# A change to a kernel

A Trainium2 kernel in raw Bass. Each change is traced through the code before it is run; then its result is given, and at the end why.

## The inputs

From the reference program:

~~~python
D_MODEL = 1024
BATCH = 1
SEQ = 256
DEPTH = 2
N_MIXERS = 2
N_SB_LAYERS = (DEPTH + 1) // 2
N_MLA_LAYERS = DEPTH // 2
Q_BLOCK = 128
EPS = 1e-6
SB_HEADS = 16
SB_HEAD_DIM = D_MODEL // SB_HEADS
MLA_HEADS = 16
MLA_Q_LORA = 256
MLA_KV_LORA = 128
MLA_NOPE_DIM = 64
MLA_ROPE_DIM = 32
MLA_V_DIM = 64
ROPE_THETA = 10000.0
D_FF = 2816
FFN_RESIDUAL_WEIGHT = 0.5
N_NORMS_PER_LAYER = 6
N_A_LAYERS = DEPTH // 2
N_B_LAYERS = DEPTH - N_A_LAYERS
M_HEADS = 4
M_DV = D_MODEL // M_HEADS
M_DK = M_DV // 2
M_CHUNK = 64
GATE_CAP = 15.0
M_QK_W = M_HEADS * M_DK
M_V_W = M_HEADS * M_DV
M_IN_COLS = 2 * M_QK_W + 2 * M_V_W + 2 * M_HEADS
M_SPLITS = [M_QK_W, 2 * M_QK_W, 2 * M_QK_W + M_V_W, 2 * M_QK_W + 2 * M_V_W, 2 * M_QK_W + 2 * M_V_W + M_HEADS]
A_HEAD_DIM = 64
A_Q_HEADS = D_MODEL // A_HEAD_DIM
A_KV_HEADS = 4
A_GROUP = A_Q_HEADS // A_KV_HEADS
WINDOW = 128
ROPE_DIM = A_HEAD_DIM // 4
ROPE_THETA_2 = 500000.0
D_FF_2 = 4 * D_MODEL
PLE_DIM = 256
LN_EPS = 1e-5
def setup_inputs(seed=0):
    out = dict(first_inputs(seed))
    for name, value in second_inputs(seed + 1).items():
        if name != "x":
            out[name + "_2"] = value
    return out
def setup_inputs(seed=0):
    import zlib
    import numpy as np
    out = dict(_drawn_inputs(seed))
    spreads = {}
    factors = {'a_b_igate_2': 64.0,
     'a_head_norm_g_2': 36.907,
     'kv_b_2': 8.0,
     'b_b_q_2': 50.167,
     'b_sinks_2': 8.0,
     'b_b_o_2': 4.262,
     'ple_b_gate_2': 8.0}
    for name, (base, spread) in spreads.items():
        noise = np.random.default_rng([zlib.crc32(name.encode()), seed]).standard_normal(out[name].shape)
        drawn = base * np.exp(spread * noise) if base else spread * noise
        out[name] = __import__('jax').numpy.asarray(drawn.astype(out[name].dtype))
    for name, factor in factors.items():
        out[name] = (out[name] * factor).astype(out[name].dtype)
    return out
~~~

## The kernel

This version passes the check below. Parts that the changes do not touch are left out, as marked.

~~~python
from contextlib import ExitStack
import numpy as np
import concourse.bass as bass
from concourse import mybir
F32 = mybir.dt.float32
F32R = mybir.dt.float32r
I32 = mybir.dt.int32
ALU = mybir.AluOpType
ACT = mybir.ActivationFunctionType
AX = mybir.AxisListType
P = 128
S = 256
T = S // P
D = 1024
KD = D // P
BANK = 512
RAW = 2
RING = 4
UNIT = 2048
GW = 256
FF = 2816
FG = FF // GW
FF2 = 4096
MG = FF2 // GW
EPS = 1e-6
LN_EPS = 1e-5
HEADS = 16
HD = 64
PAIRS = HEADS // 2
QB = 3 * P
NG = 12 * KD + 3
# ... lines 32 to 38 stand in the diff
M_DK = 128
M_DV = 256
# ... lines 41 to 47 left out
STAGE_UNITS = {"ffn": 3 * FG, "sb": 16, "mla": 9, "mlstm": 17, "swa": 10, "mlp": 2 * MG, "ple": 5}
# ... lines 49 to 52 left out
        self.eng, self.sem, self.n = eng, sem, 0
    def link(self, ins):
        self.n += 1
        ins.then_inc(self.sem, 1)
        self.eng.wait_ge(self.sem, self.n)
    def count(self, ins):
        self.n += 1
        ins.then_inc(self.sem, 1)
def inverse_frequencies(theta, width):
    return (np.float32(theta) ** (-(np.arange(0, width, 2, dtype=np.float32) / np.float32(width)))).astype(np.float32)
def build(nc, a, out):
    ctx = ExitStack()
    with ctx:
        def sb(name, shape, dt=F32):
            return ctx.enter_context(nc.sbuf_tensor(name, shape, dt))
        def sem(name):
            return ctx.enter_context(nc.semaphore(name))
        x = sb("x_rows", [P, T, D])
        xn = sb("scratch_rows", [P, T, D])
        xTh = sb("turned_high", [P, KD, S], F32R)
        xTl = sb("turned_low", [P, KD, S], F32R)
        raw = sb("weights_raw", [P, RAW, UNIT])
        whi = sb("weights_high", [P, RING, UNIT], F32R)
        wlo = sb("weights_low", [P, RING, UNIT], F32R)
# ... lines 77 to 79 left out
        vec = sb("row_vectors", [P, 3, D])
        gain_rows = sb("gain_rows", [NG, P])
        gain_cols = sb("gain_columns", [P, NG])
        ident = sb("identity", [P, P])
# ... lines 84 to 86 left out
        work = sb("work", [P, 13312])
# ... lines 88 to 91 left out
        causal = sb("causal_bias", [P, QB])
        window = sb("window_bias", [P, QB])
# ... lines 94 to 105 left out
        acc = ctx.enter_context(nc.psum_tensor("acc", [P, T, D], F32))
        wk = ctx.enter_context(nc.psum_tensor("wk", [P, 4, BANK], F32))
# ... lines 108 to 110 left out
        unit_done = sem("unit_done")
        x_loaded = [sem(f"x_loaded_{t}") for t in range(T)]
        result = sem("result_ready")
# ... lines 114 to 125 left out
        mix_turned = sem("mixed_turned")
        mix_high = sem("mixed_turned_high")
# ... lines 128 to 137 left out
        dve_chain = sem("dve_chain")
# ... lines 139 to 150 left out
        mixed = sem("mixed")
# ... lines 152 to 161 left out
        def quarter_units(w):
            return w.rearrange("(h k p) (c n) -> h c p k n", p=P, k=4, n=BANK)
# ... lines 164 to 175 left out
        plan, at = [], 0
# ... lines 177 to 180 left out
        def slot(tensor, u, k):
            return tensor[:, u % tensor.shape[1], :].rearrange("p (k n) -> p k n", k=k)
        NARROW = {}
        for name, U, _ in plan:
# ... lines 185 to 204 left out
        mla_qT = work[0:MLA_W, 3072:7168].rearrange("p (h s) -> p h s", s=S)
        mla_kT = work[0:MLA_W, 7168:11264].rearrange("p (h s) -> p h s", s=S)
        mla_v = work[:, 11264:13312].rearrange("p (t d) -> p t d", t=T)
        swa_q = work[:, 0:2048].rearrange("p (t h w) -> p t h w", t=T, h=HEADS)
        swa_kv = work[:, 2048:3072].rearrange("p (t n) -> p t n", t=T)
        swa_qT = work[0:HD, 3072:7168].rearrange("p (h s) -> p h s", s=S)
        swa_kT = work[0:HD, 7168:8192].rearrange("p (h s) -> p h s", s=S)
# ... lines 212 to 232 left out
        sin2 = trig[:, 32:48].rearrange("p (t n) -> p t n", t=T)
        cos1 = trig[:, 48:80].rearrange("p (t n) -> p t n", t=T)
        cos2 = trig[:, 80:96].rearrange("p (t n) -> p t n", t=T)
        NMAX, SUMS, RECIP, SINKX, SMALL = range(5)
# ... lines 237 to 243 stand in the diff
        ple_rows = work[:, 12800:13312].rearrange("p (t n) -> p t n", t=T)
        def rope(E, order, rows, sin, cos, n, at, tiles=range(T)):
            heads = rows.shape[2]
            shape = [P, T, heads, n]
            size = T * heads * n
            prods = [work[:, at + j * size:at + (j + 1) * size]
                     .rearrange("p (t h n) -> p t h n", t=T, h=heads) for j in range(4)]
            x1, x2 = rows[:, :, :, 0:n], rows[:, :, :, n:2 * n]
            for t in tiles:
                c = cos[:, t, :].unsqueeze(1).broadcast_to([P, heads, n])
                s_ = sin[:, t, :].unsqueeze(1).broadcast_to([P, heads, n])
                for dst, src, by in ((0, x1, c), (1, x2, s_), (2, x2, c), (3, x1, s_)):
                    last = E.tensor_tensor(prods[dst][:, t], src[:, t], by, ALU.mult)
                    if not (t == tiles[-1] and dst == 3):
                        order.count(last)
            order.link(last)
            for t in tiles:
                last = E.tensor_tensor(x1[:, t], prods[0][:, t], prods[1][:, t], ALU.subtract)
                order.count(last)
                last = E.tensor_tensor(x2[:, t], prods[2][:, t], prods[3][:, t], ALU.add)
# ... lines 264 to 269 stand in the diff
        def _(sp):
            def load(u, src, k, n):
                if u >= RAW:
                    sp.wait_ge(unit_ready, u - RAW + 1)
                sp.dma_start(slot(raw, u, k)[:, :, 0:n], src).then_inc(landed[u % RAW], 16)
# ... lines 275 to 283 left out
            def mlp(U, l):
# ... lines 285 to 288 left out
                for r in (MG - 2, MG - 1):
                    load(mlp_down_unit(U, r), mlp_down[l][r], 2, D)
            def quarters(U, w, col=0, halves=2):
                w = quarter_units(w[:, col:col + halves * BANK])
# ... lines 293 to 298 stand in the diff
                    load(U + j, w[j], 8, GW)
            for t in range(T):
                sp.dma_start(x[:, t, :], x_d[:, t, :]).then_inc(x_loaded[t], 16)
            sp.dma_start(gain_rows[0:12 * KD, :], g.rearrange("l n (k p) -> (l n k) p", p=P)).then_inc(gains_loaded, 16)
            sp.dma_start(gain_rows[12 * KD:12 * KD + 2, :],
                         a["mla_q_norm"].rearrange("l (k p) -> (l k) p", p=P)).then_inc(gains_loaded, 16)
            sp.dma_start(gain_rows[12 * KD + 2:NG, :], a["mla_kv_norm"]).then_inc(gains_loaded, 16)
# ... lines 306 to 308 left out
            for s, (name, U, n) in enumerate(plan):
# ... lines 310 to 316 left out
                if name == "mla":
                    w_in, w_uq, w_ukv = a["mla_w_in"][0], a["mla_w_uq"][0], a["mla_w_ukv"][0]
                    for h in range(2):
                        load(U + h, w_in[h * BANK:(h + 1) * BANK, :].rearrange("(k p) n -> p k n", p=P), 4, MLA_IN)
                    w_uq = w_uq.rearrange("(k p) n -> p k n", p=P)
# ... lines 322 to 328 stand in the diff
                    load(U + 4, w_in[:, 3 * D:3 * D + 2 * M_HEADS].rearrange("(k p) n -> p k n", p=P), 8, 2 * M_HEADS)
                    quarters(U + 5, w_in, D)
                    columns(U + 9, w_in, 0, 4)
                    quarters(U + 13, a["a_w_out_2"][0])
# ... lines 333 to 339 stand in the diff
                    sp.dma_start(ple_rows, a["p_2"][n].rearrange("b (t p) n -> p (b t) n", p=P)).then_inc(p_loaded, 16)
                    quarters(U, a["ple_w_gate_2"][n])
                    load(U + 4, row_units(a["ple_w_proj_2"][n])[0], 2, D)
# ... lines 343 to 349 left out
        def _(pool):
# ... lines 351 to 379 left out
                               a[b][0].partition_broadcast(P)).then_inc(ml["bias_loaded"], 16)
# ... lines 381 to 395 stand in the diff
                order.count(nc.gpsimd.memset(ml_bound, 0.0))
                order.link(nc.gpsimd.memset(ml_select, 0.0))
# ... lines 398 to 408 left out
            def swa_stage():
                pool.wait_ge(trig_ready, 1)
                pool.wait_ge(swa_s["rows_kept_v"], 1)
# ... lines 412 to 426 stand in the diff
                    pool.dma_start(vec[:, n % 3, 0:v.shape[0]], v.partition_broadcast(P)).then_inc(vec_loaded[n % 3], 16)
# ... lines 428 to 435 left out
            order = Chain(pool, pool_order)
# ... lines 437 to 450 left out
        def _(pe):
            def wait_unit(u):
                pe.wait_ge(unit_ready, u + 1)
# ... lines 454 to 457 left out
                return nc.tensor.matmul(dst, ll, rh, start=False, stop=last)
# ... lines 459 to 471 stand in the diff
                    dst = wk[:, k // 2, t * S + (k % 2) * P:t * S + (k % 2 + 1) * P]
# ... lines 473 to 548 left out
            def row_tile(u, dst, k0, t, n):
                wh, wl = slot(whi, u, 4), slot(wlo, u, 4)
                r = slice(t * P, (t + 1) * P)
                for k in range(4):
                    wait_turned(k0 + k, t)
                    mm = product(dst, (xTh[:, k0 + k, r], xTl[:, k0 + k, r]), (wh[:, k, 0:n], wl[:, k, 0:n]),
                                 k0 + k == 0, k0 + k == KD - 1)
                return mm
            def row_product(U, dst, halves=2, n=BANK, last=False, turn_second=None):
                for c in range(halves):
                    u = U + 2 * c
                    if c == 0 and turn_second is not None:
                        open_rows(u, lambda j, t: row_tile(u + j, dst(t, 0), 4 * j, t, n), turn_second)
                    elif last and c == halves - 1:
                        for t in range(T):
                            for h in range(2):
                                if t == 0:
                                    wait_unit(u + h)
                                mm = row_tile(u + h, dst(t, c), 4 * h, t, n)
                                if t == T - 1:
                                    mm.then_inc(unit_done, 1)
                            if t == 0:
                                mm.then_inc(result, 1)
                    else:
                        for h in range(2):
                            wait_unit(u + h)
# ... lines 575 to 580 stand in the diff
                    group_down(ffn_units(U, r + 1)[2], r % 2, r == 0)
# ... lines 582 to 614 left out
            def sb_stage(U, turn_second):
# ... lines 616 to 646 left out
                for step in range(HEADS + 5):
# ... lines 648 to 651 left out
                    if 0 <= step - 3 < HEADS:
                        tails(step - 3)
                    if step >= 5:
# ... lines 655 to 667 stand in the diff
                    pe.wait_ge(sm["probs_ready"], h + 1)
                    if h >= 2:
                        pe.wait_ge(sm["probs_kept"], h - 1)
                    for b in range(3):
                        mm = nc.tensor.transpose(wk[:, 2 + h % 2, b * P:(b + 1) * P], hid[:, h % 3, b * P:(b + 1) * P],
                                                 ident[:, :])
# ... lines 674 to 679 stand in the diff
                    nc.tensor.matmul(acc[:, 1, c], p[:, P:S], v(h, 0), start=True, stop=False)
# ... lines 681 to 692 stand in the diff
                    kept = (f - 4) // 2 + 1
                    pe.wait_ge(sm["fill_a" if f % 2 == 0 else "fill_v"], kept)
            def mla_stage(U, turn_second):
# ... lines 696 to 733 left out
                wh, wl = whi[:, u % RING, :], wlo[:, u % RING, :]
                for j in range(PAIRS):
                    f = 2 + j
                    fill_free(mla_s, f)
                    for e in range(2):
                        c = slice((2 * j + e) * P, (2 * j + e + 1) * P)
# ... lines 740 to 761 stand in the diff
                    fill_free(sm, f)
                    for e in range(2):
                        for t in range(T):
                            mm = nc.tensor.transpose(wk[0:width, (f + shift) % 4, e * S + t * P:e * S + (t + 1) * P],
                                                     rows[:, t, 2 * j + e, :], ident[:, :])
                    mm.then_inc(sm["fill_ready"], 1)
            def mlstm_stage(U, turn_second):
# ... lines 769 to 771 left out
                wh, wl = slot(whi, u, 8), slot(wlo, u, 8)
# ... lines 773 to 823 left out
                pe.wait_ge(ml["v_kept"], 1)
                for h in range(M_HEADS):
                    outputs(h)
            def swa_stage(U, turn_second):
                pe.wait_ge(ple_s["times"], 1)
# ... lines 829 to 846 stand in the diff
                wait_unit(u)
                wh, wl = slot(whi, u, 2), slot(wlo, u, 2)
# ... lines 849 to 866 left out
            for s, (name, U, n) in enumerate(plan):
# ... lines 868 to 872 left out
                def between(s=s, m=m):
                    if plan[s + 1][0] == "mlstm":
                        turn(m + 1, x, lambda t: (x_ready, T * (s + 1) - 1 + t), 0)
# ... lines 876 to 890 left out
                if name == "mlstm":
                    mlstm_stage(U, turn_second)
                if name == "swa":
# ... lines 894 to 900 stand in the diff
        @block.scalar
        def _(act):
            chain = Chain(act, act_chain)
            A = nc.scalar.activation
# ... lines 905 to 910 left out
            def split_to(u):
                while next_unit[0] < min(u, TOTAL):
                    split(next_unit[0])
                    next_unit[0] += 1
            def root_mean_square(src, t, at, half=False):
# ... lines 916 to 918 left out
                A(stat[:, at + 2:at + 3], stat[:, at:at + 1], ACT.Sqrt, scale=(4.0 if half else 1.0) / D,
                  bias=eps[:, 1:2] if half else eps[:, 0:1]).then_inc(std_ready, 1)
            def keep_turned(m, gain, t):
                r = slice(t * P, (t + 1) * P)
                for b in range(KD // 2):
                    act.wait_ge(turned, KD * m + 4 * t + b + 1)
                    if gain is None:
                        A(xTh[:, 2 * b:2 * b + 2, r], wk[:, b, t * S:(t + 1) * S].rearrange("p (k s) -> p k s", k=2),
                          ACT.Copy).then_inc(turned_high, 1)
                    else:
                        for k in (2 * b, 2 * b + 1):
# ... lines 930 to 939 stand in the diff
                    root_mean_square(x[:, t, :], t, 4 + t)
# ... lines 941 to 1050 left out
            def pair_high(j):
                act.wait_ge(sbs["out_ready"], 2 * j + 2)
                A(xTh[:, j, :], acc[:, j % 2, 0:S], ACT.Copy).then_inc(sbs["out_high"], 1)
            def keep_fills(sm, fills, first, dst, width, shift=0):
                for f in fills:
                    if f % 2 == 0:
                        act.wait_ge(sm["fill_ready"], f - first + 1)
# ... lines 1058 to 1064 stand in the diff
                        act.wait_ge(sm["out_ready"], h - 1)
                    A(probs_T[:, h % 2, :], wk[:, 2 + h % 2, 0:QB], ACT.Copy).then_inc(sm["probs_kept"], 1)
                act.preload_act_table_set("natural_log_exp_and_others")
                for h in range(HEADS):
                    act.wait_ge(sm["max_ready"], h + 1)
                    for t, c in ((0, slice(0, P)), (1, slice(P, QB))):
                        e, at = hid[:, h % 3, c], 2 * h + t
                        ins = A(e, e, ACT.Exp, bias=att_stat[:, NMAX, at:at + 1], accum_out=att_stat[:, SUMS, at:at + 1])
# ... lines 1073 to 1084 stand in the diff
                        chain.count(A(xn[:, t, at:at + width], acc[:, t, at:at + width], ACT.Square,
                                      accum_out=stat[:, 16 + 2 * t + j:17 + 2 * t + j]))
                    act.wait_ge(act_chain, chain.n)
                    for j, width in enumerate((Q_LORA, KV_LORA)):
                        A(stat[:, 20 + 2 * t + j:21 + 2 * t + j], stat[:, 16 + 2 * t + j:17 + 2 * t + j], ACT.Sqrt,
                          scale=1.0 / width, bias=eps[:, 0:1]).then_inc(mla_s["squares"], 1)
                def keep_c(t):
                    r = slice(t * P, (t + 1) * P)
                    act.wait_ge(mla_s["c_turned"], t + 1)
                    for k, src in enumerate((wk[:, 0, t * P:(t + 1) * P], wk[:, 0, S + t * P:S + (t + 1) * P], wk[:, 1, r])):
                        ins = A(xTh[:, k, r], src, ACT.Copy, scale=gain_cols[:, 96 + k:97 + k])
                        if k:
                            ins.then_inc(mla_s["c_high"], 1)
                squares(0)
                split_to(U + 4)
                keep_c(0)
                squares(1)
                keep_c(1)
                act.wait_ge(mla_s["q_rows"], 1)
# ... lines 1104 to 1112 stand in the diff
                for t in range(T):
                    A(ml_gate[:, t, :], acc[:, t, :], ACT.Sigmoid).then_inc(ml["o_kept"], 1)
                split_to(U + 9)
                act.wait_ge(ml["biased"], 1)
                A(ml_small[:, 0:16], ml_small[:, 0:16], ACT.Tanh, scale=1.0 / GATE_CAP).then_inc(ml["tanh"], 1)
# ... lines 1118 to 1125 left out
                for h in range(M_HEADS):
                    act.wait_ge(ml["bounded"], h + 1)
                    A(ml_decay[:, h, :], ml_decay[:, h, :], ACT.Exp).then_inc(ml["decay_ready"], 1)
                split_to(U + 14)
                for j in range(2):
                    act.wait_ge(unit_done, U + 10 + j)
                    A(ml_q[:, 2 * j:2 * j + 2, :].rearrange("p h s -> p (h s)"), wk[:, 1 + j, :], ACT.Copy,
                      scale=M_DK ** -0.5).then_inc(ml["q_kept"], 1)
                    split_to(U + 15)
# ... lines 1135 to 1145 stand in the diff
            before = None
            for s, (name, U, n) in enumerate(plan + [(None, TOTAL, 0)]):
                scaled = name in ("ffn", "sb", "mla")
# ... lines 1149 to 1167 left out
                    ffn(U, hidden, opened)
                    hidden, opened = hidden + FG, opened + 1
# ... lines 1170 to 1187 stand in the diff
        def _(dve):
            chain = Chain(dve, dve_chain)
# ... lines 1190 to 1194 left out
            def split_to(u):
                while next_unit[0] < min(u, TOTAL):
                    split(next_unit[0])
                    next_unit[0] += 1
            def keep_turned(m, gain, t):
                r = slice(t * P, (t + 1) * P)
                for b in range(KD // 2):
                    dve.wait_ge(turned_high, KD * m + 4 * t + b + 1)
                    if gain is None:
                        V.tensor_tensor(xTl[:, 2 * b:2 * b + 2, r], wk[:, b, t * S:(t + 1) * S].rearrange("p (k s) -> p k s", k=2),
                                        xTh[:, 2 * b:2 * b + 2, r].bitcast(F32), ALU.subtract).then_inc(turned_kept, 1)
                    else:
                        for k in (2 * b, 2 * b + 1):
                            ins = V.scalar_tensor_tensor(xTl[:, k, r], wk[:, b, t * S + (k % 2) * P:t * S + (k % 2 + 1) * P],
# ... lines 1209 to 1218 stand in the diff
            def wait_std():
                stds[0] += 1
# ... lines 1221 to 1350 left out
            def keep_fills(sm, fills, first, dst, width, shift=0):
                for f in fills:
                    if f % 2:
                        dve.wait_ge(sm["fill_ready"], f - first + 1)
# ... lines 1355 to 1361 stand in the diff
                        dve.wait_ge(sm["probs_turned"], h - 2)
                    e = hid[:, h % 3, 0:QB]
                    chain.link(V.scalar_tensor_tensor(e, wk[:, h % 2, 0:QB], scale, bias[:, :], ALU.mult, ALU.add))
                    both = att_stat[:, NMAX, 2 * h:2 * h + 2]
                    ins = V.tensor_reduce(both[:, 0:1], e[:, 0:P], AX.X, ALU.max, negate=True)
                    if sink:
                        chain.count(ins)
                    ins = V.tensor_reduce(both[:, 1:2], e[:, P:QB], AX.X, ALU.max, negate=True)
# ... lines 1370 to 1380 left out
                def outputs(c):
                    dve.wait_ge(sm["out_ready"], 8 * c + 8)
                    n = slice(HEADS * c, HEADS * c + HEADS)
                    if sink:
                        dve.wait_ge(sm["sink_exp"], c + 1)
# ... lines 1386 to 1388 left out
                    for t in range(T):
# ... lines 1390 to 1404 stand in the diff
                    dve.wait_ge(mla_s["squares"], 2 * t + 2)
                    chain.link(V.reciprocal(stat[:, 28 + 2 * t:30 + 2 * t], stat[:, 20 + 2 * t:22 + 2 * t]))
# ... lines 1407 to 1421 left out
                    V.tensor_copy(mla_kT[NOPE:MLA_W, 0, r], wk[NOPE:MLA_W, 1, S + t * P:S + (t + 1) * P]).then_inc(mla_s["c_kept"], 1)
# ... lines 1423 to 1429 left out
                V.tensor_copy(work[:, 0:D], acc[:, 0, :]).then_inc(mla_s["rows_kept_v"], 1)
                split_to(U + 5)
                dve.wait_ge(unit_done, U + 4)
                V.tensor_copy(work[:, 1536 + D:1536 + D + BANK], wk[:, 3, :]).then_inc(mla_s["fill_v"], 1)
                V.tensor_copy(work[:, 1536:1536 + D], acc[:, 1, :]).then_inc(mla_s["rows_kept_v"], 1)
                keep_fills(mla_s, range(2, 6), 2, mla_kT, NOPE, 2)
                dve.wait_ge(mla_s["fill_v"], 1)
# ... lines 1437 to 1450 stand in the diff
                dve.wait_ge(unit_done, U + 5)
                V.tensor_tensor(ml_pre, wk[:, 0, 0:16].rearrange("p (t n) -> p t n", t=T),
                                gate_bias[:, :].unsqueeze(1).broadcast_to([P, T, 8]), ALU.add).then_inc(ml["biased"], 1)
# ... lines 1454 to 1523 left out
                for t in range(T):
                    for h in range(M_HEADS):
                        c, j = slice(h * M_DV, (h + 1) * M_DV), T * h + t
# ... lines 1527 to 1554 stand in the diff
                if bias is not None:
                    for t in range(T):
                        chain.link(V.scalar_tensor_tensor(x[:, t, :], x[:, t, :], ALPHA, vec[:, bias % 3, :], ALU.mult, ALU.add))
                def add(t):
# ... lines 1559 to 1561 left out
                def normalize(t):
                    row = x[:, t, :]
                    halves = stat[:, 40 + 12 * t:52 + 12 * t]
# ... lines 1565 to 1636 left out
            for s, (name, U, n) in enumerate(plan + [(None, TOTAL, 0)]):
# ... lines 1638 to 1667 left out
                if name == "swa":
                    swa_stage(U, outs, nv)
# ... lines 1670 to 1676 stand in the diff
    import numpy as _np
# ... lines 1678 to 1688 left out
~~~

## The check

Each version is built for the chip and then run in the instruction-level simulator with its race detector on. The run must end, and the outputs must be finite and agree with the reference within bounds. A version can fail by a data race, a semaphore race, a deadlock, NaN or inf, wrong values, a read of memory that it has not written, or a refusal by the build. The simulator fills memory that was never written with NaN and refuses most reads of bytes that still belong to an earlier tile.

## Change 1, to the kernel above

~~~diff
--- before.py
+++ after.py
@@ -32,7 +32,6 @@
 Q_LORA, KV_LORA, ROPE, NOPE = 256, 128, 32, 64
 MLA_IN = Q_LORA + KV_LORA + ROPE
 MLA_W = NOPE + ROPE
-MLA_COPIES = (1, 4), (4, 16)
 KV_HEADS = 4
 ROPE2 = 16
 M_HEADS = 4
@@ -237,7 +236,7 @@
         ATT = ("rows_kept_v", "roped", "roped_v", "k_copied", "fill_ready", "fill_a", "fill_v", "v_kept", "scores_ready",
                "max_ready", "probs_ready", "probs_turned", "probs_kept", "out_ready", "sum_read", "sink_exp",
                "squares", "c_rows", "c_turned", "c_high", "c_kept")
-        mla_s = {n: sem("mla_" + n) for n in ATT + ("in_ready", "q_rows")}
+        mla_s = {n: sem("mla_" + n) for n in ATT + ("in_ready", "q_rows", "v_first")}
         swa_s = {n: sem("swa_" + n) for n in ATT}
         p_loaded = sem("ple_rows_loaded")
         ple_s = {n: sem("ple_" + n) for n in ("turned", "high", "kept", "biased", "gate", "projected", "times")}
@@ -264,6 +263,9 @@
                 if t < tiles[-1]:
                     order.count(last)
             return last
+        MIXED_AT = {"mla": 0, "mlstm": 2 * T, "swa": 3 * T}
+        def mix_bank(name, b):
+            return wk[:, b, :] if name == "mlstm" else acc[:, b, 0:BANK] if b < 2 else wk[:, b - 2, :]
         def diagonal(ap):
             return ap.rearrange("p (b n) -> p b n", n=P)[:, 0:3:2, :]
         @block.sync
@@ -293,6 +295,11 @@
                 for c in range(halves):
                     for h in range(2):
                         load(U + 2 * c + h, w[h, c], 4, BANK)
+            def by_rows(U, w):
+                w = quarter_units(w)
+                for h in range(2):
+                    for c in range(2):
+                        load(U + 2 * h + c, w[h, c], 4, BANK)
             def columns(U, w, col, n):
                 w = col_units(w[:, col:col + n * GW])
                 for j in range(n):
@@ -322,7 +329,7 @@
                     load(U + 2, w_uq[:, :, 0:D], 2, D)
                     load(U + 3, w_uq[:, :, D:D + BANK], 2, BANK)
                     load(U + 4, w_ukv.rearrange("(k p) n -> p k n", p=P), 1, UNIT)
-                    quarters(U + 5, a["mla_w_out"][0])
+                    by_rows(U + 5, a["mla_w_out"][0])
                 if name == "mlstm":
                     w_in = a["a_w_in_2"][0]
                     quarters(U, w_in, 2 * D)
@@ -333,7 +340,7 @@
                 if name == "swa":
                     quarters(U, a["kv_w_2"], 0, 1)
                     quarters(U + 2, a["b_w_q_2"][0])
-                    quarters(U + 6, a["b_w_o_2"][0])
+                    by_rows(U + 6, a["b_w_o_2"][0])
                 if name == "ple":
                     if s > 1:
                         sp.wait_ge(x_ready, T * (s - 1))
@@ -381,15 +388,12 @@
             pool.dma_start(sinks[:, :], a["b_sinks_2"][0].partition_broadcast(P)).then_inc(sinks_loaded, 16)
             def mla_stage():
                 pool.wait_ge(trig_ready, 1)
+                pool.wait_ge(mla_s["c_kept"], 8)
+                pool.dma_start(mla_kT[NOPE:MLA_W, 1:HEADS, :],
+                               mla_kT[NOPE:MLA_W, 0:1, :].broadcast_to([ROPE, HEADS - 1, S])).then_inc(mla_s["k_copied"], 16)
                 pool.wait_ge(mla_s["fill_a"], 1)
                 pool.wait_ge(mla_s["rows_kept_v"], 1)
                 rope(nc.gpsimd, order, mla_q[:, :, :, NOPE:MLA_W], sin1, cos1, ROPE // 2, 3072, [0]).then_inc(mla_s["roped"], 1)
-                pool.wait_ge(mla_s["roped"], 1)
-                pool.wait_ge(mla_s["c_kept"], 8)
-                for h, end in MLA_COPIES:
-                    nc.gpsimd.tensor_copy(mla_kT[NOPE:MLA_W, h:end, :],
-                                          mla_kT[NOPE:MLA_W, 0:1, :].broadcast_to([ROPE, end - h, S]),
-                                          ).then_inc(mla_s["k_copied"], 1)
             def mlstm_stage(s, nv):
                 if s:
                     pool.wait_ge(x_ready, T * s)
@@ -412,15 +416,15 @@
                 k = swa_kv[:, :, 0:KV_HEADS * HD].rearrange("p t (h w) -> p t h w", w=HD)
                 rope(nc.gpsimd, order, k[:, :, :, 0:ROPE2], sin2, cos2, ROPE2 // 2, 8192).then_inc(swa_s["roped"], 1)
                 pool.wait_ge(swa_s["roped"], 1)
-                pool.wait_ge(swa_s["rows_kept_v"], 2)
-                rope(nc.gpsimd, order, swa_q[:, :, :, 0:ROPE2], sin2, cos2, ROPE2 // 2, 8192, [0]).then_inc(swa_s["roped"], 1)
+                pool.wait_ge(swa_s["rows_kept_v"], 3)
+                rope(nc.gpsimd, order, swa_q[:, :, 8:HEADS, 0:ROPE2], sin2, cos2, ROPE2 // 2, 8192).then_inc(swa_s["roped"], 1)
             def vectors(upto):
                 while sent[0] < min(upto, len(VECTORS)):
                     n = sent[0]
                     if n >= 3:
                         _, s, j = VECTORS[n - 3]
                         if STAGES[s] == "swa" and j < 2:
-                            pool.wait_ge(*((swa_s["rows_kept_v"], 1), (swa_s["roped_v"], 1))[j])
+                            pool.wait_ge(swa_s["rows_kept_v"], (1, 3)[j])
                         else:
                             pool.wait_ge(x_ready, T * (s + 1))
                     v = VECTORS[n][0]
@@ -459,13 +463,22 @@
             fresh, mix_fresh = [None] * T, [None]
             def turn_mixed(o):
                 for t in range(T):
-                    pe.wait_ge(mixed, T * o + t + 1)
+                    pe.wait_ge(mixed, MIXED_AT["mlstm"] + t + 1)
                     for k in range(KD):
                         mm = nc.tensor.transpose(wk[:, k // 2, (k % 2) * S + t * P:(k % 2) * S + (t + 1) * P],
                                                  xn[:, t, k * P:(k + 1) * P], ident[:, :])
                         if t == T - 1 and k % 2:
                             mm.then_inc(mix_turned, 1)
                 mix_fresh[0] = o
+            def turn_half(name, c):
+                for t in range(T):
+                    pe.wait_ge(mixed, MIXED_AT[name] + T * c + t + 1)
+                    for k in range(4 * c, 4 * c + 4):
+                        at = (k % 2) * S + t * P
+                        mm = nc.tensor.transpose(mix_bank(name, k // 2)[:, at:at + P], xn[:, t, k * P:(k + 1) * P],
+                                                 ident[:, :])
+                        if t == T - 1 and k % 2:
+                            mm.then_inc(mix_turned, 1)
             def turn(m, src, ready, t, scaled=False):
                 pe.wait_ge(*ready(t))
                 for k in range(KD):
@@ -575,6 +588,24 @@
                             for t in range(T):
                                 mm = row_tile(u + h, dst(t, c), 4 * h, t, n)
                             mm.then_inc(unit_done, 1)
+            def out_product(U, name, o):
+                mix_fresh[0] = o
+                for c in range(2):
+                    wait_unit(U + c)
+                    for t in range(T):
+                        mm = row_tile(U + c, acc[:, t, c * BANK:(c + 1) * BANK], 0, t, BANK)
+                    mm.then_inc(unit_done, 1)
+                    if c == 0:
+                        turn_half(name, 1)
+                for t in range(T):
+                    for c in range(2):
+                        if t == 0:
+                            wait_unit(U + 2 + c)
+                        mm = row_tile(U + 2 + c, acc[:, t, c * BANK:(c + 1) * BANK], 4, t, BANK)
+                        if t == T - 1:
+                            mm.then_inc(unit_done, 1)
+                    if t == 0:
+                        mm.then_inc(result, 1)
             def ffn(U, H, turn_second, between):
                 def down(r):
                     pe.wait_ge(hidden_ready, H + r + 1)
@@ -655,13 +686,26 @@
                         values(step - 5)
                 pe.wait_ge(sbs["out_kept"], PAIRS)
                 row_product(U + 12, lambda t, c: acc[:, t, c * BANK:(c + 1) * BANK], last=True)
-            def attention(sm, qT, kT, v):
+            def attention(name, sm, qT, kT, v, between):
+                late = name == "swa"
+                def turn_late(i):
+                    if i == 0:
+                        pe.wait_ge(sm["roped"], 2)
+                    for b in range(2):
+                        if i:
+                            pe.wait_ge(sm["fill_v" if b else "fill_a"], 4)
+                        for e in range(2):
+                            for t in range(T):
+                                at = BANK + e * S + t * P
+                                mm = nc.tensor.transpose(acc[0:HD, b, at:at + P], swa_q[:, t, 8 + 4 * i + 2 * b + e, :],
+                                                         ident[:, :])
+                        mm.then_inc(sm["fill_ready"], 1)
                 def scores(h):
                     s = wk[:, h % 2, :]
                     if h >= 2:
                         pe.wait_ge(sm["max_ready"], h - 1)
-                    if sm is mla_s and h == MLA_COPIES[1][0]:
-                        pe.wait_ge(sm["k_copied"], 2)
+                    if late and h >= 8 and h % 2 == 0:
+                        pe.wait_ge(sm["fill_v" if h % 4 else "fill_a"], 4 + (h >= 12))
                     nc.tensor.matmul(s[:, 0:P], qT[:, h, 0:P], kT(h)[:, 0:P], start=True, stop=True)
                     nc.tensor.matmul(s[:, P:QB], qT[:, h, P:S], kT(h), start=True, stop=True).then_inc(sm["scores_ready"], 1)
                 def turn_probs(h):
@@ -674,6 +718,11 @@
                     mm.then_inc(sm["probs_turned"], 1)
                 def values(h):
                     pe.wait_ge(sm["probs_kept"], h + 1)
+                    if name == "mla" and h == 0:
+                        pe.wait_ge(sm["v_kept"], 2)
+                    if late and h == 8:
+                        pe.wait_ge(sm["fill_a"], 5)
+                        pe.wait_ge(sm["fill_v"], 5)
                     c = slice(h * HD, (h + 1) * HD)
                     p = probs_T[:, h % 2, :]
                     nc.tensor.matmul(acc[:, 0, c], p[:, 0:P], v(h, 0), start=True, stop=True)
@@ -681,12 +730,17 @@
                     nc.tensor.matmul(acc[:, 1, c], p[:, S:QB], v(h, 1), start=False, stop=True).then_inc(sm["out_ready"], 1)
                 scores(0)
                 scores(1)
+                between()
                 for h in range(HEADS):
                     if h + 2 < HEADS:
                         scores(h + 2)
                     turn_probs(h)
                     if h:
                         values(h - 1)
+                    if late and h in (4, 5):
+                        turn_late(h - 4)
+                    if h == HEADS - 3:
+                        turn_half(name, 0)
                 values(HEADS - 1)
             def fill_free(sm, f):
                 if f >= 4:
@@ -740,22 +794,24 @@
                         mm = product(wk[:, (f + 2) % 4, e * S:(e + 1) * S], (wh[:, c], wl[:, c]), (xTh[:, 2, :], xTl[:, 2, :]), True, True)
                     mm.then_inc(mla_s["fill_ready"], 1)
                 pe.wait_ge(mla_s["rows_kept_v"], 2)
-                wh, wl = slot(whi, u, HEADS), slot(wlo, u, HEADS)
-                for t in range(T):
+                def v_tile(t):
+                    wh, wl = slot(whi, u, HEADS), slot(wlo, u, HEADS)
                     r = slice(t * P, (t + 1) * P)
                     for c in range(2):
                         h = slice(8 * c, 8 * c + 8)
                         mm = product(acc[:, t, c * BANK:(c + 1) * BANK], (xTh[:, 2, r], xTl[:, 2, r]),
                                      (wh[:, h, NOPE:P], wl[:, h, NOPE:P]), True, True)
-                mm.then_inc(unit_done, 1)
+                    return mm
+                v_tile(0).then_inc(mla_s["v_first"], 1)
                 pe.wait_ge(mla_s["roped"], 1)
                 pe.wait_ge(mla_s["roped_v"], 1)
                 turn_heads(mla_s, 10, mla_q, HEADS, MLA_W, 2)
                 pe.wait_ge(mla_s["fill_a"], 9)
                 pe.wait_ge(mla_s["fill_v"], 9)
-                pe.wait_ge(mla_s["k_copied"], 1)
-                pe.wait_ge(mla_s["v_kept"], 1)
-                attention(mla_s, mla_qT, lambda h: mla_kT[:, h, :], lambda h, t: mla_v[:, t, h * HD:(h + 1) * HD])
+                pe.wait_ge(mla_s["k_copied"], 16)
+                def between():
+                    v_tile(1).then_inc(unit_done, 1)
+                attention("mla", mla_s, mla_qT, lambda h: mla_kT[:, h, :], lambda h, t: mla_v[:, t, h * HD:(h + 1) * HD], between)
             def turn_heads(sm, f0, rows, heads, width, shift=0):
                 for j in range(heads // 2):
                     f = f0 + j
@@ -829,18 +885,25 @@
                 row_product(U, lambda t, c: acc[:, t, BANK:D], halves=1, turn_second=turn_second)
                 row_product(U + 2, lambda t, c: acc[:, t, 0:BANK], halves=1)
                 pe.wait_ge(swa_s["rows_kept_v"], 1)
-                row_product(U + 4, lambda t, c: acc[:, t, BANK:D], halves=1)
+                def second_half(h, t):
+                    return row_tile(U + 4 + h, acc[:, t, BANK:D], 4 * h, t, BANK)
                 k = swa_kv[:, :, 0:KV_HEADS * HD].rearrange("p t (h w) -> p t h w", w=HD)
+                wait_unit(U + 4)
+                second_half(0, 0)
                 pe.wait_ge(swa_s["roped"], 1)
                 turn_heads(swa_s, 0, k, KV_HEADS, HD, 2)
-                pe.wait_ge(swa_s["roped"], 2)
+                second_half(0, 1).then_inc(unit_done, 1)
                 pe.wait_ge(swa_s["roped_v"], 1)
-                turn_heads(swa_s, 2, swa_q, HEADS, HD, 2)
-                pe.wait_ge(swa_s["fill_a"], 5)
-                pe.wait_ge(swa_s["fill_v"], 5)
+                turn_heads(swa_s, 2, swa_q, 8, HD, 2)
+                wait_unit(U + 5)
+                second_half(1, 0)
+                pe.wait_ge(swa_s["fill_a"], 3)
+                pe.wait_ge(swa_s["fill_v"], 3)
+                def between():
+                    second_half(1, 1).then_inc(unit_done, 1)
                 group = HEADS // KV_HEADS
-                attention(swa_s, swa_qT, lambda h: swa_kT[:, h // group, :],
-                          lambda h, t: swa_kv[:, t, (KV_HEADS + h // group) * HD:(KV_HEADS + h // group + 1) * HD])
+                attention("swa", swa_s, swa_qT, lambda h: swa_kT[:, h // group, :],
+                          lambda h, t: swa_kv[:, t, (KV_HEADS + h // group) * HD:(KV_HEADS + h // group + 1) * HD], between)
             def ple_stage(U, n, turn_second):
                 row_product(U, lambda t, c: acc[:, t, c * BANK:(c + 1) * BANK], last=True, turn_second=turn_second)
                 u = U + 4
@@ -894,7 +957,10 @@
                     swa_stage(U, turn_second)
                 if name == "ple":
                     ple_stage(U, n, turn_second)
-                if name in ("mla", "mlstm", "swa"):
+                if name in ("mla", "swa"):
+                    out_product(U + STAGE_UNITS[name] - 4, name, outs)
+                    outs += 1
+                if name == "mlstm":
                     turn_mixed(outs)
                     outs += 1
                     row_product(U + STAGE_UNITS[name] - 4, lambda t, c: acc[:, t, c * BANK:(c + 1) * BANK], last=True)
@@ -930,10 +996,11 @@
                             ins = A(xTh[:, k, r], wk[:, b, t * S + (k % 2) * P:t * S + (k % 2 + 1) * P], ACT.Copy,
                                     scale=gain[:, k:k + 1])
                         ins.then_inc(turned_high, 1)
-            def keep_mixed(o):
-                for b in range(KD // 2):
+            def keep_mixed(name, o, pairs):
+                for b in pairs:
                     act.wait_ge(mix_turned, KD // 2 * o + b + 1)
-                    A(xTh[:, 2 * b:2 * b + 2, :].rearrange("p k s -> p (k s)"), wk[:, b, :], ACT.Copy).then_inc(mix_high, 1)
+                    A(xTh[:, 2 * b:2 * b + 2, :].rearrange("p k s -> p (k s)"), mix_bank(name, b),
+                      ACT.Copy).then_inc(mix_high, 1)
             def enter_first(m, gain):
                 for t in range(T):
                     act.wait_ge(x_loaded[t], 16)
@@ -1058,7 +1125,7 @@
                         j = f - fills[0]
                         A(dst[0:width, 2 * j:2 * j + 2, :], wk[0:width, (f + shift) % 4, :].rearrange(
                             "p (e s) -> p e s", e=2), ACT.Copy).then_inc(sm["fill_a"], 1)
-            def attention(sm, sink):
+            def attention(name, o, sm, sink):
                 def keep_probs(h):
                     act.wait_ge(sm["probs_turned"], h + 1)
                     if h >= 2:
@@ -1073,12 +1140,18 @@
                     ins.then_inc(sm["probs_ready"], 1)
                     if h:
                         keep_probs(h - 1)
+                    if sink and h in (5, 6):
+                        act.wait_ge(sm["fill_ready"], 2 * h - 3)
+                        A(swa_qT[:, 4 * h - 12:4 * h - 10, :], acc[0:HD, 0, BANK:D].rearrange("p (e s) -> p e s", e=2),
+                          ACT.Copy).then_inc(sm["fill_a"], 1)
+                    if h == HEADS - 2:
+                        keep_mixed(name, o, range(2))
                     if sink and h in (8, HEADS - 1):
                         c = slice(0, HEADS) if h == 8 else slice(HEADS, 2 * HEADS)
                         act.wait_ge(sm["sum_read"], (h + 1) // 8)
                         A(att_stat[:, SMALL, c], att_stat[:, SINKX, c], ACT.Exp).then_inc(sm["sink_exp"], 1)
                 keep_probs(HEADS - 1)
-            def mla_stage(U):
+            def mla_stage(U, o):
                 def squares(t):
                     act.wait_ge(*((unit_done, U + 2) if t else (mla_s["in_ready"], 1)))
                     for j, (at, width) in enumerate(((0, Q_LORA), (Q_LORA, KV_LORA))):
@@ -1104,9 +1177,11 @@
                 A(work[:, D:D + BANK], wk[:, 2, :], ACT.Copy).then_inc(mla_s["fill_a"], 1)
                 split_to(U + 5)
                 keep_fills(mla_s, range(2, 10), 2, mla_kT, NOPE, 2)
+                split_to(U + 6)
+                keep_fills(mla_s, range(10, 18), 2, mla_qT, MLA_W, 2)
                 split_to(U + 7)
-                keep_fills(mla_s, range(10, 18), 2, mla_qT, MLA_W, 2)
-                attention(mla_s, False)
+                attention("mla", o, mla_s, False)
+                split_to(U + 8)
             def mlstm_stage(U):
                 split_to(U + 8)
                 act.wait_ge(unit_done, U + 4)
@@ -1135,11 +1210,13 @@
                 act.preload_act_table_set("sqrt_and_others")
                 act.wait_ge(ml["var_ready"], 1)
                 A(ml_half, ml_var, ACT.Sqrt, bias=eps[:, 2:3]).then_inc(ml["dev_ready"], 1)
-            def swa_stage(U):
+            def swa_stage(U, o):
+                split_to(U + 7)
+                keep_fills(swa_s, range(0, 2), 0, swa_kT, HD, 2)
+                keep_fills(swa_s, range(2, 6), 0, swa_qT, HD, 2)
                 split_to(U + 8)
-                keep_fills(swa_s, range(0, 2), 0, swa_kT, HD, 2)
-                keep_fills(swa_s, range(2, 10), 0, swa_qT, HD, 2)
-                attention(swa_s, True)
+                attention("swa", o, swa_s, True)
+                split_to(U + 9)
             m = hidden = norms = opened = outs = 0
             act.preload_act_table_set("sqrt_and_others")
             act.wait_ge(eps_ready, 3)
@@ -1170,18 +1247,18 @@
                 if name == "sb":
                     sb_stage(U)
                 if name == "mla":
-                    mla_stage(U)
+                    mla_stage(U, outs)
                 if name == "mlp":
                     mlp(U, hidden, opened, n)
                     hidden, opened = hidden + MG, opened + 2
                 if name == "mlstm":
                     mlstm_stage(U)
                 if name == "swa":
-                    swa_stage(U)
+                    swa_stage(U, outs)
                 if name == "ple":
                     split_to(U + 6)
                 if name in ("mla", "mlstm", "swa"):
-                    keep_mixed(outs)
+                    keep_mixed(name, outs, range(0 if name == "mlstm" else 2, KD // 2))
                     outs += 1
                     split_to(U + STAGE_UNITS[name] + 2)
         @block.vector
@@ -1209,10 +1286,10 @@
                                                          gain[:, k:k + 1], xTh[:, k, r].bitcast(F32),
                                                          ALU.mult, ALU.subtract)
                         ins.then_inc(turned_kept, 1)
-            def keep_mixed(o):
-                for b in range(KD // 2):
+            def keep_mixed(name, o, pairs):
+                for b in pairs:
                     dve.wait_ge(mix_high, KD // 2 * o + b + 1)
-                    V.tensor_tensor(xTl[:, 2 * b:2 * b + 2, :].rearrange("p k s -> p (k s)"), wk[:, b, :],
+                    V.tensor_tensor(xTl[:, 2 * b:2 * b + 2, :].rearrange("p k s -> p (k s)"), mix_bank(name, b),
                                     xTh[:, 2 * b:2 * b + 2, :].rearrange("p k s -> p (k s)").bitcast(F32),
                                     ALU.subtract).then_inc(mix_kept, 1)
             stds = [0]
@@ -1355,7 +1432,7 @@
                         j = f - fills[0]
                         V.tensor_copy(dst[0:width, 2 * j:2 * j + 2, :], wk[0:width, (f + shift) % 4, :].rearrange(
                             "p (e s) -> p e s", e=2)).then_inc(sm["fill_v"], 1)
-            def attention(sm, scale, bias, sink, mixed_before):
+            def attention(name, o, U, sm, scale, bias, sink, after_two):
                 def maxima(h):
                     dve.wait_ge(sm["scores_ready"], h + 1)
                     if h >= 3:
@@ -1390,15 +1467,24 @@
                         ins = V.tensor_tensor(xn[:, t, c * BANK:(c + 1) * BANK].rearrange("p (h w) -> p h w", w=HD),
                                               acc[:, t, c * BANK:(c + 1) * BANK].rearrange("p (h w) -> p h w", w=HD),
                                               r[:, :, t:t + 1].broadcast_to([P, 8, HD]), ALU.mult)
-                        if c:
-                            ins.then_inc(mixed, 1)
+                        ins.then_inc(mixed, 1)
                 for h in range(HEADS):
                     maxima(h)
+                    if h == 1:
+                        after_two()
+                    if h in (3, 9):
+                        split_to(U + STAGE_UNITS[name] - 3 + h // 9)
+                    if sink and h in (6, 7):
+                        dve.wait_ge(sm["fill_ready"], 2 * h - 4)
+                        V.tensor_copy(swa_qT[:, 4 * h - 14:4 * h - 12, :], acc[0:HD, 1, BANK:D].rearrange(
+                            "p (e s) -> p e s", e=2)).then_inc(sm["fill_v"], 1)
                     if h in (7, 15) and sink:
                         sink_terms(h // 8)
                     if h == 11:
                         outputs(0)
+                keep_mixed(name, o, range(2))
                 outputs(1)
+                split_to(U + STAGE_UNITS[name] - 1)
             def mla_stage(U, outs):
                 k_rows = xn[:, :, 3 * P + NOPE:3 * P + MLA_W]
                 def rows(t):
@@ -1437,14 +1523,13 @@
                 dve.wait_ge(mla_s["rows_kept_v"], 2)
                 rope(V, chain, mla_q[:, :, :, NOPE:MLA_W], sin1, cos1, ROPE // 2, 3072, [1]).then_inc(mla_s["roped_v"], 1)
                 keep_fills(mla_s, range(6, 10), 2, mla_kT[:, 8:], NOPE, 2)
-                split_to(U + 7)
-                dve.wait_ge(unit_done, U + 5)
-                for t in range(T):
-                    ins = V.tensor_copy(mla_v[:, t, :], acc[:, t, :])
-                ins.then_inc(mla_s["v_kept"], 1)
+                def keep_v(t):
+                    dve.wait_ge(*((unit_done, U + 5) if t else (mla_s["v_first"], 1)))
+                    V.tensor_copy(mla_v[:, t, :], acc[:, t, :]).then_inc(mla_s["v_kept"], 1)
+                keep_v(0)
                 keep_fills(mla_s, range(10, 18), 2, mla_qT, MLA_W, 2)
                 dve.wait_ge(bias_ready, 3)
-                attention(mla_s, MLA_W ** -0.5, causal, False, outs)
+                attention("mla", outs, U, mla_s, MLA_W ** -0.5, causal, False, lambda: keep_v(1))
             def mlstm_stage(U):
                 split_to(U + 9)
                 dve.wait_ge(ml["bias_loaded"], 32)
@@ -1527,28 +1612,35 @@
                         ins = V.tensor_scalar(xn[:, t, c], xn[:, t, c], ml_scale[:, j:j + 1], None, ALU.mult)
                         ins.then_inc(mixed, 1) if h == M_HEADS - 1 else chain.count(ins)
             def swa_stage(U, outs, nv):
-                split_to(U + 5)
+                split_to(U + 4)
                 dve.wait_ge(unit_done, U + 2)
                 dve.wait_ge(vec_loaded[nv % 3], 16 * (nv // 3 + 1))
                 for t in range(T):
                     ins = V.tensor_tensor(swa_kv[:, t, :], acc[:, t, BANK:D], vec[:, nv % 3, 0:BANK], ALU.add)
                 ins.then_inc(swa_s["rows_kept_v"], 1)
-                split_to(U + 7)
-                dve.wait_ge(unit_done, U + 6)
+                split_to(U + 6)
                 nv += 1
                 dve.wait_ge(vec_loaded[nv % 3], 16 * (nv // 3 + 1))
-                V.tensor_tensor(work[:, 0:D], acc[:, 0, :], vec[:, nv % 3, :], ALU.add).then_inc(swa_s["rows_kept_v"], 1)
-                chain.link(V.tensor_tensor(work[:, D:2 * D], acc[:, 1, :], vec[:, nv % 3, :], ALU.add))
+                def keep_rows(c):
+                    dve.wait_ge(unit_done, U + 4 + 2 * c)
+                    n = slice(c * BANK, (c + 1) * BANK)
+                    for t in range(T):
+                        ins = V.tensor_tensor(work[:, t * D + c * BANK:t * D + (c + 1) * BANK], acc[:, t, n],
+                                              vec[:, nv % 3, n], ALU.add)
+                        if t == 0:
+                            chain.count(ins)
+                    ins.then_inc(swa_s["rows_kept_v"], 1)
+                keep_rows(0)
+                dve.wait_ge(dve_chain, chain.n)
+                dve.wait_ge(swa_s["rows_kept_v"], 2)
                 dve.wait_ge(trig_ready, 1)
-                dve.wait_ge(swa_s["roped"], 1)
-                rope(V, chain, swa_q[:, :, :, 0:ROPE2], sin2, cos2, ROPE2 // 2, 8192, [1]).then_inc(swa_s["roped_v"], 1)
-                split_to(U + 8)
+                rope(V, chain, swa_q[:, :, 0:8, 0:ROPE2], sin2, cos2, ROPE2 // 2, 9216).then_inc(swa_s["roped_v"], 1)
                 keep_fills(swa_s, range(0, 2), 0, swa_kT, HD, 2)
-                keep_fills(swa_s, range(2, 10), 0, swa_qT, HD, 2)
+                keep_fills(swa_s, range(2, 6), 0, swa_qT, HD, 2)
                 dve.wait_ge(bias_ready, 3)
                 dve.wait_ge(sinks_loaded, 16)
                 chain.link(V.tensor_scalar(minus_sinks[:, :], sinks[:, :], -1.0, None, ALU.mult))
-                attention(swa_s, HD ** -0.5, window, True, outs)
+                attention("swa", outs, U, swa_s, HD ** -0.5, window, True, lambda: keep_rows(1))
             def leave_norm(s, U, norms, nv, bias, m):
                 for n in (nv, nv + 1) + ((bias,) if bias is not None else ()):
                     dve.wait_ge(vec_loaded[n % 3], 16 * (n // 3 + 1))
@@ -1670,7 +1762,7 @@
                 if name == "ple":
                     split_to(U + 6)
                 if name in ("mla", "mlstm", "swa"):
-                    keep_mixed(outs)
+                    keep_mixed(name, outs, range(0 if name == "mlstm" else 2, KD // 2))
                     outs += 1
                     split_to(U + STAGE_UNITS[name] + 2)
 def kernel(**inputs):
~~~

### Trace

1. The hunks in order.
   - `MLA_COPIES` goes. `mla_s` gains `v_first`. `MIXED_AT` and `mix_bank` are new.
   - `by_rows` reorders the output weight units of mla and swa.
   - Pool: the k-rope copies become one DMA (+16). The second swa rope covers heads 8–15. A vector gate becomes `rows_kept_v` 1 or 3.
   - PE: `turn_half`, `out_product`, `turn_late` and `between` are new, and the mla v tiles are split in two and the swa second q half in four.
   - ACT and DVE: partial `keep_mixed`, late fills into `swa_qT`, moved `split_to`, `keep_v`, `keep_rows`, and a `mixed` increment for both halves.

2. `MIXED_AT`. Attention `outputs(c)` now increments `mixed` for both c and both t, so mla ends at 4. mlstm adds one per t and ends at 6. swa ends at 10. The bases 0, 4 and 6 match 0, 2T and 3T, and `turn_mixed` waits for 5 and 6.

3. The k DMA. The source `mla_kT[64:96, 0:1]` is complete at `c_kept` 8, since DVE increments the semaphore on that copy. The destination is partitions 64–95, heads 1–15, while concurrent `keep_fills` into `mla_kT` write partitions 0–63. The rope products occupy columns 3072–5120 and the DMA occupies 7424–11264, so they are disjoint. A repeated source is allowed, each destination element is named once, and the Trainium skill's DMA page says that the full 16 means the data landed. PE waits `k_copied` 16 before `scores(0)`, which replaces both removed waits.

4. mla v. `v_tile(0)` writes acc banks 0 and 1 after `rows_kept_v` 2, and DVE `keep_v(0)` waits `v_first`. `v_tile(1)` writes banks 2 and 3 after `scores(1)`. It posts the unit_done of U+4, which `keep_v(1)` awaits after `maxima(1)`. `values(0)` waits `v_kept` 2 before it touches acc or reads `mla_v`. At that time PE has needed only `max_ready` 2 and the probabilities of heads 0 and 1, so no cycle forms.

5. swa q. DVE `keep_rows(0)` needs unit_done U+4 and raises `rows_kept_v` to 2. It counts its t=0 instruction, then waits both semaphores before its rope. The DVE products are 4×128 columns at 9216–9728, and the pool products are at most 512 at 8192–8704, so dropping the `roped` wait exposes no overlap there. `keep_rows(1)` needs unit_done U+6, posted by `second_half(1, 1)`, and raises the count to 3. Pool then ropes heads 8–15 of both tiles, and `turn_late(0)` waits `roped` 2.

6. Is an accumulation group broken by transposes between `second_half(0, t)` and `second_half(1, t)`? Those transposes go to wk, the partial sums sit in acc banks 1 and 3, and a first matmul clears only its own bank. The sums survive.

7. Fill counts. `turn_heads` makes f=0..5, so `fill_a` and `fill_v` reach 3 each and `fill_ready` reaches 6. `turn_late(0)` posts 7 and 8; `turn_late(1)` posts 9 and 10 after fills 4 and 4. ACT at h=5 waits 7 and writes heads 8–9; at h=6 it waits 9 and writes 12–13. DVE at h=6 waits 8 and writes 10–11; at h=7 it waits 10 and writes 14–15. The PE source `8 + 4 * i + 2 * b + e` gives the same heads. `scores(8)`, `scores(10)`, `scores(12)` and `scores(14)` wait fill_a 4, fill_v 4, fill_a 5 and fill_v 5. `values(8)` waits 5 and 5 before overwriting banks 1 and 3.

8. Can `turn_late(1)` deadlock at PE h=5? It waits ACT h=5, which needs `max_ready` 6 and `probs_turned` 5, both reachable. It also waits DVE h=6, which needs `scores_ready` 7 (issued at PE h=4), `probs_turned` 4 and `fill_ready` 8. All precede the wait. DVE h=7 needs `scores_ready` 8, from `scores(7)` ahead of `turn_late(1)`, and posts its maximum before waiting for fill 10.

9. `turn_half(name, 0)` at h=13. For t=0 it waits `mixed` base+1, yet k=2,3 write `acc[:, 1, 0:BANK]`, which the t=1 instruction of `outputs(0)` reads. Is that a bank race? PE has already passed `turn_probs(13)`, which waits `probs_ready` 14, hence ACT's wait on `max_ready` 14, hence DVE `maxima(13)`. `outputs(0)` is issued at DVE h=11. The PSUM page of the Trainium skill calls VectorE's queue strict FIFO. Chain waits inside `maxima` separate the instructions further. Both reads are over by then. `values(12)` onward uses banks 1 and 3 only.

10. ACT at h=14 waits `mix_turned` o·4+1 and +2, and PE posts both at h=13 needing only `values(12)` and `mixed`. It overwrites `xTh` k=0..3, whose last reads by `v_tile` or `second_half` are earlier on PE. DVE follows `mix_high`, then runs `outputs(1)`.

11. `out_product`. c=0 writes banks 0 and 2 while DVE may read banks 1 and 3. `turn_half(name, 1)` then waits all of `mixed` before c=1 writes banks 1 and 3, and it turns into wk banks 0 and 1, whose scores DVE finished in `maxima`. Units: `by_rows` loads (h0,c0), (h0,c1), (h1,c0), (h1,c1), read as U+c and U+2+c, with unit_done posted in that order. The body of `wait_turned` is left out; it is called per k, and `mix_fresh` is set before the first call, so the first half needs only pairs 0 and 1.

12. Splits, mla. ACT reaches U+6 before attention and U+7 after. DVE takes U+5 at h=3, U+6 at h=9 and U+7 at the end. PE's first two output units are ready without U+8. U+8 comes after `keep_mixed`, whose turn follows c=0, and ring reuse needs only unit U+4. swa: ACT covers U+6, then U+7, then U+8; DVE covers U+5, then U+6, U+7 and U+8. SP's load of U+6 needs DVE's split of U+4, which precedes `keep_rows(0)`. No cycle appears.

13. The vector gate. Slot j=1 is last read by `keep_rows(1)`, which posts 3. The old gate also needed work inside pool's swa stage, so the call position, left out, cannot newly precede it. The riskiest new access is the early transpose into `acc[:, 1, 0:BANK]`, closed by `probs_ready` 14 behind DVE's in-order `outputs(0)`. Nothing printed breaks, so the forecast is a pass, with some doubt for left-out `split` and `wait_turned`.

Verdict before the run: it passes the check (chance of passing: 80 in 100).

### Result

The version passed the check. It also gave the right result on a Trainium2 chip.

## Why change 1 passed

A near version failed with a semaphore race:

~~~text
SemaphoreRace: PE (I-5982) waits for semaphore $189 mla_k_copied >= 16, which can be met by Pool (I-682) (incremented it to 16) and also by Pool (I-683) (incremented it to 32): on hardware the wait may pass after either.
~~~

From that version to this one:

~~~diff
--- before.py
+++ after.py
@@ -33,5 +33,4 @@
 MLA_IN = Q_LORA + KV_LORA + ROPE
 MLA_W = NOPE + ROPE
-MLA_COPIES = (1, 4), (4, 16)
 KV_HEADS = 4
 ROPE2 = 16
@@ -391,7 +390,6 @@
                 pool.wait_ge(trig_ready, 1)
                 pool.wait_ge(mla_s["c_kept"], 8)
-                for h, end in MLA_COPIES:
-                    pool.dma_start(mla_kT[NOPE:MLA_W, h:end, :],
-                                   mla_kT[NOPE:MLA_W, 0:1, :].broadcast_to([ROPE, end - h, S])).then_inc(mla_s["k_copied"], 16)
+                pool.dma_start(mla_kT[NOPE:MLA_W, 1:HEADS, :],
+                               mla_kT[NOPE:MLA_W, 0:1, :].broadcast_to([ROPE, HEADS - 1, S])).then_inc(mla_s["k_copied"], 16)
                 pool.wait_ge(mla_s["fill_a"], 1)
                 pool.wait_ge(mla_s["rows_kept_v"], 1)
@@ -709,6 +707,4 @@
                     if late and h >= 8 and h % 2 == 0:
                         pe.wait_ge(sm["fill_v" if h % 4 else "fill_a"], 4 + (h >= 12))
-                    if sm is mla_s and h == MLA_COPIES[1][0]:
-                        pe.wait_ge(sm["k_copied"], 32)
                     nc.tensor.matmul(s[:, 0:P], qT[:, h, 0:P], kT(h)[:, 0:P], start=True, stop=True)
                     nc.tensor.matmul(s[:, P:QB], qT[:, h, P:S], kT(h), start=True, stop=True).then_inc(sm["scores_ready"], 1)
~~~

The change moves the copies of the roped keys from two Pool `tensor_copy` instructions to a DMA. It could break most easily at PE's `pe.wait_ge(mla_s["k_copied"], 16)` before `scores(0)`. The near version issued two DMAs, for heads 1–3 and 4–15, each adding 16 to `mla_k_copied`. Nothing waited between them. PE waited for 16 first and for 32 at head 4.

The message says that the wait for 16 can be met by Pool I-682 or by Pool I-683. The DMA skill page gives the chip rule: a DMA's engines finish independently, and with two DMAs in flight on one semaphore the later one's early completions can fill the count. `scores(1)` could then read a head whose copy had not landed. That outcome on a chip is not run.

Here `mla_kT[NOPE:MLA_W, 1:HEADS, :]` is filled by one DMA, the only printed increment of `k_copied`, so 16 means that all 15 heads have landed. Its source is ordered by `pool.wait_ge(mla_s["c_kept"], 8)`. With no second copy, the wait inside `scores` is not needed. The kernel before the change also used two increments of 1, with waits for 1 and 2, but from compute instructions on one in-order Pool queue, not from DMAs.

The trace in hindsight. Step 3 decided it: it pairs one +16 DMA with the wait for 16 and cites the full-count rule. It never asks whether a second increment could meet that wait, which is the near version's fault.

Step 10 is false in "needing only `values(12)` and `mixed`": at h=13 PE also passes `turn_probs(13)`, which waits `probs_ready` 14 and `probs_kept` 12, as step 9 partly states. ACT has posted both before it waits at h=14, so no cycle follows.

Steps 11 and 12 rest on left-out bodies of `wait_turned` and `split`; step 13 rests on the unprinted position of the `vectors` call. The pass settles those doubts for the simulator's check, and the chip result was right too.

To carry over. When compute copies that signal one semaphore are turned into DMAs, count the DMAs in flight on that semaphore: when nothing orders one DMA after another's completion or after the wait, a wait for an intermediate multiple of 16 does not say which DMA landed, while one DMA with a wait for its full 16 does.
